# A change to a kernel

A Trainium2 kernel in raw Bass. Each change is traced through the code before it is run; then its result is given, and at the end why.

## The inputs

From the reference program:

~~~python
D_MODEL = 1024
BATCH = 1
SEQ = 128
DEPTH = 2
DEC_BATCH = 1
DEC_SEQ = 512
PAST_LEN = 128
GRID_W = 64
N_DIR = 2
N_ADA = 6
RMS_EPS = 1e-6
N_A_LAYERS = (DEPTH + 1) // 2
N_B_LAYERS = DEPTH // 2
A_HEADS = 8
A_DK = D_MODEL // 16
A_DV = D_MODEL // A_HEADS
A_CHUNK = 64
A_QK = A_HEADS * A_DK
A_V = A_HEADS * A_DV
A_COLS = 2 * A_QK + 2 * A_V + 2 * N_DIR * A_HEADS
B_HEAD_DIM = 64
B_HEADS = D_MODEL // B_HEAD_DIM
B_LORA_W = 64
B_LORA_A = 64
B_LORA_G = 128
B_DECAY_SCALE = 0.606531
B_LN_EPS = 64e-5
D_FF = 128 * ((8 * D_MODEL // 3 + 127) // 128)
N_EXPERTS = 8
TOP_K = 2
D_FF_EXPERT = D_FF // 2
kernel_name = 'bidir_mlstm_rwkv7_prefix_diffusion_step'
~~~

The reference program's inputs, by name, type and shape:

~~~text
x_prompt: float32 [1, 128, 1024]
x_sample: float32 [1, 512, 1024]
state_mlstm_C: float32 [1, 1, 2, 8, 64, 128]
state_mlstm_n: float32 [1, 1, 2, 8, 64]
state_mlstm_m: float32 [1, 1, 2, 8]
state_rwkv_S: float32 [1, 1, 2, 16, 64, 64]
c: float32 [1, 1024]
c_ctx: float32 [1024]
w_ada: float32 [2, 1024, 6144]
b_ada: float32 [2, 6144]
g_norm1: float32 [2, 1024]
g_norm2: float32 [2, 1024]
w_m_in: float32 [1, 1024, 3104]
b_m_in: float32 [1, 3104]
g_m_head: float32 [1, 1024]
w_m_out: float32 [1, 1024, 1024]
mu_rwkv: float32 [1, 6, 1024]
w_rkv: float32 [1, 3, 1024, 1024]
w_decay0: float32 [1, 2, 1024]
w_decay1: float32 [1, 2, 1024, 64]
w_decay2: float32 [1, 2, 64, 1024]
w_iclr0: float32 [1, 2, 1024]
w_iclr1: float32 [1, 2, 1024, 64]
w_iclr2: float32 [1, 2, 64, 1024]
w_gate1: float32 [1, 1024, 128]
w_gate2: float32 [1, 128, 1024]
k_k: float32 [1, 1024]
k_a: float32 [1, 1024]
r_k: float32 [1, 16, 64]
g_ln_x: float32 [1, 1024]
b_ln_x: float32 [1, 1024]
w_rwkv_out: float32 [1, 1024, 1024]
w_ff_gu: float32 [1, 1024, 5632]
w_ff_down: float32 [1, 2816, 1024]
w_router: float32 [1, 1024, 8]
b_router: float32 [1, 8]
w_exp_gu: float32 [1, 8, 1024, 2816]
w_exp_down: float32 [1, 8, 1408, 1024]
g_final: float32 [1024]
~~~

## The kernel

This version passes the check below. Parts that the changes do not touch are left out, as marked.

~~~python
from contextlib import ExitStack
import numpy as np
import concourse.bass as bass
from concourse import mybir
F32 = mybir.dt.float32
ALU = mybir.AluOpType
ACT = mybir.ActivationFunctionType
AX = mybir.AxisListType
P = 128
D = 1024
KT = D // P
LAT, CTX = 512, 128
# ... lines 13 to 16 left out
AH, DK, DV = 8, 64, 128
CH = TOK // P
BH, HD = 16, 64
# ... lines 20 to 28 left out
RING = 3
# ... lines 30 to 38 left out
for _name, _w in (("in_scale", IN_TILES), ("eps", 1), ("ln_eps", 1), ("kk_back", 1), ("ident", 128), ("ones", 128), ("headones", 128), ("headmean", 128), ("center", 128),
                  ("neg0", 128), ("neg1", 128), ("strict0", 128), ("within", 4 * HD), ("off", 6 * HD), ("eye64", HD),
# ... lines 41 to 45 left out
VEC = {}
# ... lines 47 to 53 left out
class Steps:
    def __init__(self, sem, names):
        self.sem, self.names, self.at = sem, names, {n: k + 1 for k, n in enumerate(names)}
        assert len(self.at) == len(names)
        self.next = 0
    def done(self, ins, name):
        assert self.names[self.next] == name, (self.names[self.next], name)
        self.next = (self.next + 1) % len(self.names)
        ins.then_inc(self.sem, 1)
    def wait(self, eng, name, lap=0):
        eng.wait_ge(self.sem, lap * len(self.names) + self.at[name])
# ... lines 65 to 76 left out
def mlstm_steps():
# ... lines 78 to 83 left out
    for n, (c, kind) in enumerate(VK):
# ... lines 85 to 124 left out
LEVELS = (4, 8, 16, 32, 64)
OFF = {2: 0, 4: 1, 8: 2, 16: 3, 32: 4, 64: 5}
UNITS = 2 * C64
PAIRS = (((0, 2, 4, 6), (1, 3, 5, 7)), ((10, 12, 14, 16), (11, 13, 15, 17)), ((8, 18), (9, 19)))
PIECES = [(k, i) for i in range(3) for k in ("GK", "GB")] + [("V", 0)] + [(k, i) for i in range(3) for k in ("KB", "Q", "MV")]
BYACT = ("V", "KB", "Q", "MV")
PREP = {"pe": ["w0", "a0", "w1", "a1", "knorm", "gate", "bonus"],
        "act": ["thw0", "tha0", "sqk", "thw1", "tha1", "knln", "knorm", "e10", "e20", "pend0", "e11", "e21", "pend1", "gate"],
        "dve": ["c0", "f0", "kd0", "kmax", "kk", "b0", "R0", "Q0", "K0", "B0", "c1", "f1", "kd1", "b1", "R1", "Q1", "K1", "B1", "kds", "rk", "rkk", "yb"]}
# ... lines 134 to 140 stand in the diff
        "dve": [n for i in range(3) for n in (f"PT{i}", f"RW{i}")]}
RUN = {"f": [(t, t + 1) for t in range(7)], "b": [(17 - t, 16 - t) for t in range(7)], "cf": [(8, 9), (9, None)], "cb": [(19, 18), (18, None)]}
ROWS = [("f", "b", 0), ("cf", "cb", 0), ("f", "b", 1), ("f", "b", 2), ("cf", "cb", 1)] + [("f", "b", t) for t in range(3, 7)]
CHAIN = {"pe": ["in0"] + [n for k, (fa, bd, t) in enumerate(ROWS) for n in ([f"{fa}{t}", f"{bd}{t}"] if k != 1 else []) + (["cf0", "cb0"] if k == 0 else []) + ([f"in{k + 1}"] if 0 < k < 8 else [])] + ["y"], "act": [f"{fa}{t}" for fa, bd, t in ROWS],
         "dve": [f"{bd}{t}" for fa, bd, t in ROWS]}
LAST = {"pe": ["yc", "var"], "act": ["sq", "ln", "std"], "dve": ["y", "yn", "yg"]}
HT = TOK // 2
# ... lines 148 to 161 left out
def build(nc, A):
    with ExitStack() as ctx:
# ... lines 164 to 180 left out
        PS = ctx.enter_context(nc.psum_tensor("PS", [P, 8, 512], F32))
        psf = PS[:].rearrange("p b n -> p (b n)")
        def cst(name, rows=slice(0, P)):
            a, w = CONST[name]
            return const[rows, a:a + w]
# ... lines 186 to 190 left out
        class Region:
            def __init__(self):
                self.at = 0
            def __call__(self, *shape):
                n = int(np.prod(shape))
                v = arena[:, self.at:self.at + n]
                self.at += n
                assert self.at <= NA, self.at
# ... lines 199 to 214 left out
        vaug_at = r.at
# ... lines 216 to 219 left out
        r.at = vaug_at + ADA_SLOTS * KT * 256 + 2 * 256
# ... lines 221 to 255 left out
        def late_tile(group, q, kt):
            at = late_at[group][q] + kt * 256
            if group == 10 and q == 3 and kt >= SPLIT_KT:
                at = split_at + (kt - SPLIT_KT) * 256
            return arena[:, at:at + 256]
# ... lines 261 to 264 left out
        sums_at = r.at
# ... lines 266 to 273 left out
        r.at = sums_at
# ... lines 275 to 282 left out
        kbt_at = r.at
        KBt = r(UNITS, 2, HD)
        la_at = r.at
        LA = r(UNITS, 2, HD)
        LTm = r(3, UNITS, HD)
        XX = r(UNITS, 2, HD)
        BY = r(UNITS, HD)
# ... lines 290 to 292 left out
        split = r.at
# ... lines 294 to 306 left out
        y_in = lambda j: T7 if j + 1 < KT else T0
        y_normed = lambda j: T6 if j + 1 < KT else T1
        WU = XX
        PT = BY
        first_banks = {"a0": 0, "w1": 2, "a1": 4, "gate": 2}
        prep_out = lambda j, which: psf[:, 512 * first_banks.get(which, 6):][:, 0:TOK] if j == 0 else psf[:, 3072:3072 + TOK]
        chunk_of = lambda u: u % C64
        Barb = lambda hs, u: arena[hs, kbt_at + u * 128 + HD:kbt_at + u * 128 + HD + 2 * (la_at - kbt_at)].rearrange("p (a n) -> p a n", a=2)[:, :, 0:HD]
# ... lines 315 to 320 stand in the diff
            return a[:, 10 * i:10 * i + 8].rearrange("p (k r) n -> p r k n", r=2)
        def bank_pair(b, i, w):
            n = len(PAIRS[i][0])
            return PS[:, b:b + 2, 0:n * w].rearrange("p r (k m) -> p r k m", k=n)
        def eyes(i):
            return cst("eye64").unsqueeze(1).unsqueeze(1).to_broadcast([P, 2, len(PAIRS[i][0]), HD])
        merged = lambda a: a.rearrange("p u a n -> p u (a n)")
        r = Region()
# ... lines 329 to 333 left out
        assert r.at <= split, (r.at, split)
        rkv_t = blocks(arena[:, r.at:], 3)
        assert r.at + 3 * KT // 2 * HT <= split + 3 * TOK
# ... lines 337 to 346 left out
        routed = r.at
# ... lines 348 to 350 left out
        r.at = routed
# ... lines 352 to 402 left out
        masks = Steps(sem("masks"), MASKS)
        inv_pe, inv_act, inv_dve = (Steps(sem(f"inv_{e}"), INV[e]) for e in ("pe", "act", "dve"))
# ... lines 405 to 435 left out
        base, after = {}, []
# ... lines 437 to 455 left out
        LO, HI = slice(0, HT), slice(HT, TOK)
        def seven_bank(k, name, first=0):
            b = (first + 7 * k + SEVEN.index(name)) % 6
# ... lines 459 to 461 left out
        def ffd_bank(p, name):
            return PS[:, (FF_LAST + 7 * p + PRODUCTS.index(name)) % 6, 0:HT]
        def tile_done(eng, name, t):
            eng.wait_ge(tiles_done, t + (base[name] + 1))
        def stream(sp, dram, first, count, width):
            n0 = slab_n["sp"]
            def load(k, slot):
                src = dram[k + first] if isinstance(k, int) else dram[bass.ds(k + first, 1)].rearrange("a p n -> p (a n)")
                sp.dma_start(ring[:, slot, 0:width], src).then_inc(slab_ready[slot], 16)
# ... lines 471 to 489 left out
        def slabs(pe, count, body):
            n0 = slab_n["pe"]
            def one(k, u, lap):
                slot = (n0 + u) % RING
                pe.wait_ge(slab_ready[slot], lap * 16 + 16 * ((n0 + u) // RING + 1))
                body(k, u, slot)
# ... lines 496 to 524 left out
        def _(sp):
# ... lines 526 to 626 left out
            with sp.Fori(0, NE) as e:
                n0 = slab_n["sp"]
                per = 15
                for k in range(per):
                    slot = (n0 + k) % RING
# ... lines 632 to 638 left out
                    sp.dma_start(ring[:, slot, 0:w], src).then_inc(slab_ready[slot], 16)
# ... lines 640 to 644 left out
        def _(pool):
            pool.wait_ge(loaded, 32)
            mpool.done(pool.memset(glow[0:64], 1.0), "ones")
            for d in range(2):
                rows = slice(32 * d, 32 * d + 32)
                heads = cst("ident")[rows, 32 * d:32 * d + AH].unsqueeze(2).to_broadcast([32, AH, 64])
# ... lines 651 to 713 left out
            for j in range(KT):
                off = lambda lv, n: cst("off")[:, OFF[lv] * HD:(OFF[lv] + 1) * HD].unsqueeze(1).to_broadcast([P, n, HD])
                off2 = cst("off")[:, 0:HD].unsqueeze(1).unsqueeze(1)
                if j:
                    inv_pe.wait(pool, "Y162", j - 1)
                    chain_pe.wait(pool, "y", j - 1)
                for i in range(3):
                    gram_dve.wait(pool, f"GB{i}", j)
                    masks.done(pool.tensor_tensor(of_pair(LTm[:, 0], i), of_pair(LA[:, :, 0], i), off2.to_broadcast([P, 2, len(PAIRS[i][0]), HD]), ALU.mult), f"off2{i}")
                    masks.wait(pool, f"off2{i}", j)
                    masks.done(pool.tensor_tensor(of_pair(XX[:, :, 1], i), eyes(i), of_pair(LTm[:, 0], i), ALU.subtract), f"xt{i}")
                for lv in LEVELS:
                    if lv == 16:
                        masks.wait(pool, "xt2", j)
                    if lv >= 16:
                        inv_pe.wait(pool, f"Y{lv // 8}2", j)
                    elif j:
                        inv_pe.wait(pool, f"Y{lv * 8}2", j - 1)
# ... lines 732 to 749 left out
        def _(pe):
# ... lines 751 to 825 left out
            def tokens_wait(name, steps, lap=0):
                if name in ("P5", "P4", "P6", "P7"):
                    steps.wait(pe, {"P5": "T1", "P4": "T4", "P6": "T2", "P7": "T3"}[name], lap)
            def normed(n, name, first):
                at = {"P1": 0, "P2": 4}.get(name)
                if not first or at is None:
                    return None
                return lambda i: normed_wait(pe, n, at + i)
# ... lines 834 to 893 left out
            def scores(u):
                n, hf = u // 2, u % 2
                tok = slice(MGRP[n][1] * P, (MGRP[n][1] + 1) * P)
                for i in range(4):
                    pr, pair = slice(64 * (i % 2), 64 * (i % 2) + 64), 2 * hf + i // 2
# ... lines 899 to 911 left out
            for u in range(NU):
# ... lines 913 to 915 left out
                tok = slice(c * P, (c + 1) * P)
# ... lines 917 to 926 left out
                for i in range(4):
                    pr, pair = slice(64 * (i % 2), 64 * (i % 2) + 64), 2 * hf + i // 2
# ... lines 929 to 950 left out
            for k, n in enumerate(SECOND):
# ... lines 952 to 982 left out
            part_of = lambda i: next(g for g, (a, b) in enumerate(FFD_PARTS) if a <= i < b)
            def ffd_bank_free(p, name):
                i = 7 * p + PRODUCTS.index(name) - 6
# ... lines 986 to 1029 left out
            def lora(k, u, slot):
                w = ring[:, slot, 0:KT * 256].rearrange("p (kt n) -> p kt n", kt=KT)
# ... lines 1032 to 1042 left out
            eye_of = lambda hs: cst("eye64", hs)
# ... lines 1044 to 1049 left out
            def lora_mm(j, which):
                d, kind = int(which[1]), "wa".index(which[0])
                dd = slice(64 * d, 64 * d + 64)
                if which == "w0":
                    pe.wait_ge(l2_in, 16 * j + 16)
                    if j:
                        inv_act.wait(pe, "M2", j - 1)
# ... lines 1057 to 1078 left out
            def piece(j, n):
# ... lines 1080 to 1092 left out
                if kind == "V":
                    for k in range(5):
                        for r in range(2):
                            c = 2 * k + r
                            for h, hs in enumerate(heads):
                                m = pe.matmul(PS[token(c, h), b + r, k * HD:(k + 1) * HD], rkv[j % 2][hs, 2, c * HD:(c + 1) * HD], eye_of(hs), start=True, stop=True)
                if kind == "KB":
                    for k in range(len(PAIRS[i][0])):
                        for w in range(2):
                            for r in range(2):
                                u = PAIRS[i][r][k]
                                for h, hs in enumerate(heads):
                                    m = pe.matmul(PS[token(u, h), b + r, (2 * k + w) * HD:(2 * k + w + 1) * HD], KBf[hs, u, w], eye_of(hs), start=True, stop=True)
                if kind in ("GK", "GB"):
                    prep_dve.wait(pe, "B1" if i else "B0", j)
                    for k in range(len(PAIRS[i][0])):
                        for r in range(2):
                            u = PAIRS[i][r][k]
                            for h, hs in enumerate(heads):
                                m = pe.matmul(PS[token(u, h), b + r, k * P:(k + 1) * P], KBf[hs, u, 0 if kind == "GK" else 1],
                                              QR[hs, u, 0:2 + j % 2:1 + j % 2], start=True, stop=True)
                if kind == "Q":
                    for k in range(len(PAIRS[i][0])):
                        for r in range(2):
                            u = PAIRS[i][r][k]
                            for hs in heads:
                                m = pe.matmul(PS[hs, b + r, k * HD:(k + 1) * HD], QR[hs, u, 0], eye_of(hs), start=True, stop=True)
                if kind == "MV":
                    gram_dve.wait(pe, f"GK{i}", j)
                    gram_act.wait(pe, "V0", j)
                    for k in range(len(PAIRS[i][0])):
                        for r in range(2):
                            u = PAIRS[i][r][k]
                            for h, hs in enumerate(heads):
                                m = pe.matmul(PS[hs, b + r, k * HD:(k + 1) * HD], MA[token(u, h), u, 0], Vt[token(u, h), chunk_of(u)], start=True, stop=True)
                gram_pe.done(m, f"{kind}{i}")
            def first_inverse(j, i):
# ... lines 1130 to 1150 stand in the diff
                    inv_act.wait(pe, f"M{i}", j)
# ... lines 1152 to 1179 stand in the diff
                for k in range(len(PAIRS[i][0])):
                    for r in range(2):
                        u = PAIRS[i][r][k]
                        for h, hs in enumerate(heads):
                            m = pe.matmul(PS[token(u, h), 2 * i + r, k * P:(k + 1) * P], XX[hs, u, 1], QM[hs, u].rearrange("p a n -> p (a n)"), start=True, stop=True)
                post_pe.done(m, f"WU{i}")
            def transition(j, i):
# ... lines 1187 to 1192 left out
                for k in range(len(PAIRS[i][0])):
                    for r in range(2):
                        u = PAIRS[i][r][k]
                        for h, hs in enumerate(heads):
                            m = pe.matmul(PS[hs, b + r, k * P:(k + 1) * P], WU[token(u, h), u, 0], Barb(token(u, h), u), start=True, stop=True)
                post_pe.done(m, f"PR{i}")
            def y_at(hs, u):
                c = u % C64
                return PS[hs, 4 + c % 2, (c // 2) * HD:(c // 2 + 1) * HD]
            def y_inputs(j):
                masks.wait(pe, "Ark", j)
                for c in range(C64):
                    for h, hs in enumerate(heads):
                        pe.matmul(y_at(hs, c), Vt[token(c, h), c], MA[token(c, h), c, 1], start=c < 2, stop=False)
                for u in range(UNITS):
                    for h, hs in enumerate(heads):
                        m = pe.matmul(y_at(hs, u), WU[token(u, h), u, 1], LA[token(u, h), u, 1], start=False, stop=False)
                post_pe.done(m, "end")
            def state_inputs(j, n):
                fa, bd, t = ROWS[n]
                for run in ((fa, bd) if RUN[fa][t][0] % 2 or n == 1 else (bd, fa)):
# ... lines 1214 to 1217 left out
                    for h, hs in enumerate(heads):
                        pe.matmul(PS[hs, 2 + q, 0:HD], KBt[token(u, h), u, 0], Vt[token(u, h), chunk_of(u)], start=True, stop=False)
                    for h, hs in enumerate(heads):
                        m = pe.matmul(PS[hs, 2 + q, 0:HD], KBt[token(u, h), u, 1], WU[token(u, h), u, 1], start=False, stop=first)
# ... lines 1222 to 1225 left out
            def chain_step(j, n):
                fa, bd, t = ROWS[n]
                chain_pe.wait(pe, f"in{n}", j)
                for q, run in enumerate((fa, bd)):
# ... lines 1230 to 1232 left out
                    for hs in heads:
                        m = pe.matmul(PS[hs, 2 + q, 0:HD], PT[hs, u], St[hs, u], start=False, stop=True)
                    chain_pe.done(m, f"{run}{t}")
            def y_state(u):
                for hs in heads:
                    m = pe.matmul(y_at(hs, u), St[hs, u], QR[hs, u, 1 + par], start=False, stop=u in (10, 7))
# ... lines 1239 to 1244 left out
                piece(0, n)
                if n == 9:
                    bonus(0)
            for j in range(KT):
                nxt = j + 1 < KT
                par = j % 2
                gram_dve.wait(pe, "GB2", j)
# ... lines 1252 to 1259 stand in the diff
                    for i in range(3):
                        correction(j, lv, i)
                    if nxt and lv < 16:
                        lora_mm(j + 1, {4: "a0", 8: "a1"}[lv])
                    for i in range(3):
                        double(j, lv, i)
                    if nxt and lv == 4:
# ... lines 1267 to 1282 left out
                for n, (fa, bd, t) in enumerate(ROWS):
# ... lines 1284 to 1334 left out
            for c in range(CH):
                m = pe.transpose(PS[:, 2, c * NE:(c + 1) * NE], logit_rows[0:NE, c * P:(c + 1) * P], cst("ident", slice(0, NE))[:, 0:NE])
# ... lines 1337 to 1364 left out
            with pe.If(dense):
                pe.wait_ge(hnt_ready, 2 * CH)
                pe.wait_ge(comb_ready, 1)
                for e in range(NE):
                    pe.wait_ge(free["cb"], e + 1)
                    for c in range(CH):
                        m = pe.matmul(acc(e % 3)[:, c * P:(c + 1) * P], comb_w[:, c, e:e + 1].to_broadcast([P, P]), cst("ident"),
# ... lines 1372 to 1374 left out
                with pe.Fori(0, NE) as e:
                    for k in range(15):
                        slot = (n0 + k) % RING
                        pe.wait_ge(slab_ready[slot], e * 80 + 16 * ((n0 + k) // RING + 1))
                        if k < ET:
                            w = ring[:, slot, 0:KT * 256].rearrange("p (kt n) -> p kt n", kt=KT)
                        else:
                            w = ring[:, slot, :].rearrange("p (kt n) -> p kt n", kt=ET)
# ... lines 1383 to 1409 left out
            with pe.Else():
                def products(e):
                    for k in range(15):
                        slot = (n0 + k) % RING
                        pe.wait_ge(slab_ready[slot], e * 80 + 16 * ((n0 + k) // RING + 1))
                        if k < ET:
                            w = ring[:, slot, 0:KT * 256].rearrange("p (kt n) -> p kt n", kt=KT)
# ... lines 1417 to 1424 left out
                        else:
                            w = ring[:, slot, :].rearrange("p (kt n) -> p kt n", kt=ET)
# ... lines 1427 to 1450 left out
                with pe.Fori(1, NE) as e:
                    pe.wait_ge(xg_in, e * 32 + 32)
                    for i in range(4):
                        if i == 2:
                            pe.wait_ge(yo_dve, e * 2 + 2)
                        for t in range(2):
                            b0 = t * 256
                            kts = slice((2 * i + t) * P, (2 * i + t + 1) * P)
                            pe.transpose(PS[:, (1, 2, 6, 7)[i], b0:b0 + P], xg[:, 0, kts], cst("ident"))
                            m = pe.transpose(PS[:, (1, 2, 6, 7)[i], b0 + P:b0 + CAP], xg[0:CAP - P, 1, kts],
                                             cst("ident", slice(0, CAP - P))[:, 0:CAP - P])
# ... lines 1462 to 1482 left out
        def _(act):
            def norm_a(n, buf, done=None, at=0):
                for kt in range(KT):
                    if done:
                        act.wait_ge(done, at + kt + 1)
# ... lines 1488 to 1499 left out
            def copy_rows(group, bank):
# ... lines 1501 to 1503 left out
                act.activation(ada_rows[:, group % 2], PS[:, bank, 0:256], ACT.Copy).then_inc(ada_copied, 1)
            copy_rows(0, 0)
            copy_rows(1, 1)
            def copy_late(group):
                act.wait_ge(ada_used, group + 1)
                act.activation(late_rows[group], late_bank[group], ACT.Copy).then_inc(ada_copied, 1)
            def norm_b(n, buf, layer, which):
                for kt in range(KT):
                    act.wait_ge(norm_x, 8 * n + kt + 1)
                    for s, (lo, hi) in enumerate(HALVES[0:1] if kt in BY_VECTOR[n] else HALVES):
# ... lines 1514 to 1518 left out
            R = slice(0, 64)
# ... lines 1520 to 1540 left out
            def finish_in(k):
                for n in (2 * k, 2 * k + 1):
                    in_dve.wait(act, "C22" if n % 2 else "C12", k)
                    if n < 18:
                        act.activation(z[:, n], z[:, n], ACT.Copy, scale=DK ** -0.5).then_inc(in_fin, 1)
# ... lines 1546 to 1562 left out
            for n, (c, kind) in enumerate(VK):
                if kind != "k":
                    mpe.wait(act, f"T{n}")
                    dst = vaug[:, c, 4 * int(kind[1]):4 * int(kind[1]) + 4, 0:DV]
                    mact.done(act.activation(dst, PS[:, n % 4, :].rearrange("p (h n) -> p h n", h=4), ACT.Copy), f"T{n}")
            finish_in(IN_SLABS - 1)
            def square_rows(n):
                c = MGRP[n][1]
                mpool.wait(act, f"add{2 * n + 1}")
                if n != SECOND[0]:
                    mdve.wait(act, f"ms{SECOND[SECOND.index(n) - 1]}")
# ... lines 1574 to 1592 left out
            def residual_laps(n, buf, pe_steps, act_steps, dve_steps, u, tiles):
                for k in range(4):
# ... lines 1595 to 1597 left out
                    act_steps.done(act.activation(u[0], seven_bank(k, "P1"), ACT.Copy), "c1")
# ... lines 1599 to 1609 left out
            halves = (slice(0, HT), slice(HT, TOK))
            for k in range(FT):
# ... lines 1612 to 1614 left out
                ffg_act.done(act.activation(ff_u[0], seven_bank(k, "P1"), ACT.Copy), "c1")
                for n, after_c in enumerate(("C11", "C12")):
# ... lines 1617 to 1619 left out
            for p in range(4):
# ... lines 1621 to 1623 left out
                ffd_act.done(act.activation(c1d, ffd_bank(p, "P1"), ACT.Copy), "c1")
# ... lines 1625 to 1630 left out
            for n in (1, 2, 5, 3):
                on, an = neg[n]
                act.activation(on, an, ACT.Copy, scale=-1.0).then_inc(xx_act, 1)
            act.wait_ge(zero_stored, 64)
            def store_pair(k):
                for m, name in enumerate(("C12", "C22")):
                    slot = 2 * (k % 2) + m
                    rk_dve.wait(act, name, k)
                    act.dma_start(A["rkv_s"][2 * (k % 4) + m, :, k // 4, :], stage[:, slot]).then_inc(stored[slot], 16)
            for k in range(12):
# ... lines 1641 to 1643 left out
                rk_act.done(act.activation(rkv_u[0], seven_bank(k, "P1"), ACT.Copy), "c1")
# ... lines 1645 to 1648 left out
            for t, fn in enumerate((ACT.Tanh, ACT.Copy, ACT.Sigmoid)):
# ... lines 1650 to 1672 left out
            def chunk_ends(j, d):
                prep_act.wait(act, f"e1{d}", j)
                k = 0 if d else 63
                prep_act.done(act.activation(pend[:, j % 2, d * C64:(d + 1) * C64].unsqueeze(2),
                                             T5.rearrange("p (c n) -> p c n", c=C64)[:, :, k:k + 1], ACT.Copy), f"pend{d}")
            def gate(j):
                prep_pe.wait(act, "gate", j)
                prep_dve.wait(act, "b1", j)
                prep_act.done(act.activation(gk[:, j], prep_out(j, "gate"), ACT.Copy), "gate")
            def piece(j, n):
# ... lines 1683 to 1691 left out
                elif kind == "KB":
                    dst, src = of_pair(merged(KBt), i), bank_pair(b, i, P)
                else:
                    dst, src = of_pair(QM[:, :, int(kind == "MV")], i), bank_pair(b, i, HD)
                gram_act.done(act.activation(dst, src, ACT.Copy), f"{kind}{i}")
            def sides(j):
                for i in range(3):
                    n = len(PAIRS[i][0])
                    inv_pe.wait(act, f"M{i}", j)
                    inv_act.done(act.activation(of_pair(XX[:, :, 1], i)[:, 1], PS[:, 6 + i % 2, 0:n * HD].rearrange("p (k m) -> p k m", k=n), ACT.Copy), f"M{i}")
            def doubled(j, lv):
# ... lines 1703 to 1709 stand in the diff
                run, bd, t = ROWS[n]
                u, to = RUN[run][t]
                chain_pe.wait(act, f"{run}{t}", j)
                chain_act.done(act.activation(So[:, 0] if to is None else St[:, to], PS[:, 2, 0:HD], ACT.Copy, scale=pend[:, j % 2, u:u + 1]), f"{run}{t}")
            rates(0, 0)
            key_square(0)
            rates(0, 1)
# ... lines 1717 to 1724 left out
            for j in range(KT):
# ... lines 1726 to 1747 left out
                for i in range(3):
                    post_pe.wait(act, f"WU{i}", j)
                    post_act.done(act.activation(of_pair(merged(WU), i), bank_pair(2 * i, i, P), ACT.Copy, scale=-1.0), f"WU{i}")
# ... lines 1751 to 1753 left out
                for n, (fa, bd, t) in enumerate(ROWS):
# ... lines 1755 to 1772 left out
            for n in range(2 * CH):
                act.wait_ge(hnt_t, n + 1)
                act.activation(hnt[:, n // 2, (n % 2) * 512:(n % 2) * 512 + 512], PS[:, 3 + n % 5, :], ACT.Copy).then_inc(hnt_ready, 1)
# ... lines 1776 to 1779 left out
            with act.If(dense):
                credit(act, free["cb"], 3)
                for e in range(NE):
                    act.wait_ge(cb_full, e + 1)
                    act.activation(cb[:, e], acc(e % 3), ACT.Copy).then_inc(free["cb"], 1)
# ... lines 1785 to 1789 left out
            with act.Else():
# ... lines 1791 to 1800 left out
                def expert(e, last):
                    for i in (0, 2):
                        act.wait_ge(xg_t, e * 4 + (i + 1))
                        src = PS[:, (1, 2, 6, 7)[i], :].rearrange("p (t n) -> p t n", t=2)[:, :, 0:CAP]
                        act.activation(xe[:, 2 * i:2 * i + 2], src, ACT.Copy).then_inc(xe_act, 1)
# ... lines 1806 to 1812 left out
                    for o in range(4):
                        tile_done(act, "moe", e * 30 + (2 * ET + 2 * o))
                        act.activation(yf[:, 2 * o], PS[:, 4, 0:CAP], ACT.Copy).then_inc(yf_act, 1)
                    for half in range(2):
# ... lines 1817 to 1819 left out
                        act.activation(yo[:, 0, half * 512:half * 512 + 512], PS[:, 4 + half, :], ACT.Copy).then_inc(yo_act, 1)
# ... lines 1821 to 1828 left out
                def first_row(c):
                    act.wait_ge(gathered[c], 32)
                    act.activation(hnt[:, c], hnt[:, c], ACT.Copy, scale=p1[:, c:c + 1]).then_inc(weighted, 1)
# ... lines 1832 to 1848 left out
        def _(dve):
# ... lines 1850 to 1877 left out
            link(dve.tensor_tensor(db_in[:].unsqueeze(2), b_pairs[:, :, 1:2], b_pairs[:, :, 0:1], ALU.subtract))
            for kt in range(1, KT - 2):
                add_square(0, hn, kt)
            def sums_ahead(n, k, pe_steps, sums):
# ... lines 1882 to 1887 left out
                sums.done(dve.tensor_tensor(a21, a11, a21, ALU.subtract), "S3")
                sums.done(dve.tensor_tensor(fourth_sum(n), a12, a11, ALU.add), "S4a")
                sums.wait(dve, "S4a", k)
                sums.done(dve.tensor_tensor(fourth_sum(n), fourth_sum(n), first_sum(n), ALU.subtract), "S4")
            def second_sum(n, k, pe_steps, sums):
# ... lines 1893 to 1895 left out
                sums.done(dve.tensor_tensor(a11, first_sum(n), a11, ALU.subtract), "S2")
            def token_sums(src, tok, steps, lap, first_k, pe_steps):
# ... lines 1898 to 1900 left out
                steps.done(dve.tensor_tensor(tok[0], b12, b11, ALU.subtract), "T1")
                steps.wait(dve, "T1", lap)
                steps.done(dve.tensor_tensor(tok[1], b22, tok[0], ALU.subtract), "T2")
                steps.wait(dve, "T2", lap)
                steps.done(dve.tensor_tensor(tok[2], b21, tok[1], ALU.subtract), "T4")
                steps.done(dve.tensor_tensor(b12, b22, b12, ALU.subtract), "T3")
# ... lines 1907 to 2158 left out
            mdve.done(dve.tensor_tensor(rows_of_heads(9), rows_of_heads(9), ms[:, MGRP[9][1]].unsqueeze(2).to_broadcast([P, AH, DV]), ALU.mult), "hn9")
            dve.sem_inc(mods_ready, 1)
            dve.wait_ge(og_ready, 8)
            for k, n in enumerate(SECOND):
# ... lines 2163 to 2171 left out
            def ffd_sums(p):
# ... lines 2173 to 2181 left out
                fds.done(dve.tensor_tensor(S2d, S1d, w1[:, 0], ALU.subtract), "S2")
                fds.done(dve.tensor_tensor(w2[:, 0], w1[:, 0], w2[:, 0], ALU.subtract), "S3")
                fds.wait(dve, "S2", p)
                fds.done(dve.tensor_tensor(S4d, w1[:, 1], S2d, ALU.subtract), "S4")
# ... lines 2186 to 2189 left out
            for k in range(FT):
# ... lines 2191 to 2199 left out
                for n, part in enumerate((LO, HI)):
# ... lines 2201 to 2208 left out
            for g, (a, b) in enumerate(FFD_PARTS):
                b11, b12, b21, b22 = (hid_pair[:, a:b, n // 2, (LO, HI)[n % 2]] for n in range(4))
                fdt.done(dve.tensor_tensor(T1d[:, a:b], b12, b11, ALU.subtract), f"T1{g}")
                fdt.wait(dve, f"T1{g}")
                fdt.done(dve.tensor_tensor(T2d[:, a:b], b22, T1d[:, a:b], ALU.subtract), f"T2{g}")
                fdt.wait(dve, f"T2{g}")
                fdt.done(dve.tensor_tensor(T4d[:, a:b], b21, T2d[:, a:b], ALU.subtract), f"T4{g}")
                fdt.done(dve.tensor_tensor(b12, b22, b12, ALU.subtract), f"T3{g}")
            bank = lambda name: ffd_bank(p, name)
            for p in range(4):
                done = lambda name, i: ffd_dve.done(i, name)
                self_wait = lambda name, lap=p: ffd_dve.wait(dve, name, lap)
# ... lines 2221 to 2255 left out
            def shift(pair):
                normed_wait(dve, 2, 3 if pair < 2 else KT - 1)
                for n in ((0, 4), (1,), (2, 5), (3,))[pair]:
                    (o, a, b), (on, an) = sub[n], neg[n]
                    dve.tensor_tensor(o, a, b, ALU.subtract).then_inc(xx_ready, 1)
# ... lines 2261 to 2276 left out
            for k in range(12):
                slot = 2 * (k % 2)
                second_sum(RK0 + k, k, rk_pe, rk_sums)
                if k > 1:
                    dve.wait_ge(stored[slot], 16 * (k // 2))
                    dve.wait_ge(stored[slot + 1], 16 * (k // 2))
                first_column(k, stage[:, slot], rkv_u, rk_pe, rk_act, rk_dve)
# ... lines 2284 to 2289 left out
                other_blocks(k, stage[:, slot], stage[:, slot + 1], rkv_u, rk_pe, rk_dve)
# ... lines 2291 to 2299 left out
            half = lambda d: slice(d * C64, (d + 1) * C64)
            def log_decay(j, d):
# ... lines 2302 to 2307 left out
                rev = slice(None, None, -1) if d else slice(None)
# ... lines 2309 to 2323 left out
            def features(j, d):
# ... lines 2325 to 2334 left out
                to, frm, edge = (slice(0, HD - 1), slice(1, HD), slice(HD - 1, HD)) if d else (slice(1, HD), slice(0, HD - 1), slice(0, 1))
# ... lines 2336 to 2352 left out
            def piece(j, n):
# ... lines 2354 to 2359 left out
                src, dst = bank_pair(piece_bank(n), i, P), of_pair(merged(MA if kind == "GK" else LA), i)
                if i == 2:
                    m = within.unsqueeze(1).to_broadcast([P, 2, 2, P])
                else:
                    m = within[:, i:i + 1].unsqueeze(1).to_broadcast([P, 2, 4, P])
                gram_dve.done(dve.tensor_tensor(dst, src, m, ALU.mult), f"{kind}{i}")
            def carry(j, n):
                fa, run, t = ROWS[n]
                u, to = RUN[run][t]
                chain_pe.wait(dve, f"{run}{t}", j)
                chain_dve.done(dve.tensor_scalar(So[:, 1] if to is None else St[:, to], PS[:, 3, 0:HD], pend[:, j % 2, u:u + 1], None, ALU.mult), f"{run}{t}")
            def corrected(j, lv):
                for i in range(3):
# ... lines 2373 to 2379 stand in the diff
            features(0, 0)
            log_decay(0, 1)
            rate(0, 1)
            features(0, 1)
            for n in range(len(PIECES)):
                piece(0, n)
            bonus_keys(0)
            bonus(0)
            for j in range(KT):
# ... lines 2389 to 2407 left out
                for i in range(3):
                    post_pe.wait(dve, f"PR{i}", j)
                    src = bank_pair((6, 0, 6)[i], i, P)
                    rr = of_pair(QR[:, :, 1 + j % 2], i)
                    post_dve.done(dve.tensor_tensor(of_pair(PT, i), eyes(i), src[:, :, :, 0:HD], ALU.add), f"PT{i}")
# ... lines 2413 to 2418 left out
                for n, (fa, bd, t) in enumerate(ROWS):
# ... lines 2420 to 2441 left out
            cd = cst("code").unsqueeze(1).to_broadcast([P, CH, NE])
# ... lines 2443 to 2445 left out
            link(dve.tensor_tensor(lg, PS[:, 2, 0:CH * NE].rearrange("p (c e) -> p c e", c=CH),
                                   br.unsqueeze(1).to_broadcast([P, CH, NE]), ALU.add))
            wide_ = lambda a: a.unsqueeze(2).to_broadcast([P, CH, NE])
            def top(src, mx, oh):
                link(dve.tensor_reduce(mx, src, AX.X, ALU.max))
                link(dve.tensor_tensor(eq, src, wide_(mx), ALU.is_equal))
                link(dve.tensor_tensor(eq, eq, cd, ALU.mult))
                link(dve.tensor_reduce(e12, eq, AX.X, ALU.max))
# ... lines 2454 to 2460 left out
            link(dve.tensor_tensor(e12, mx2, mx1, ALU.subtract))
# ... lines 2462 to 2465 left out
            for k, oh in enumerate((oh1, oh2)):
                link(dve.tensor_tensor(eq, oh, row_of, ALU.mult))
                link(dve.tensor_reduce(rows_f[:, k], eq, AX.X, ALU.add))
            link(dve.tensor_reduce(over, PS[:, 1, 0:NE], AX.X, ALU.max))
# ... lines 2470 to 2514 left out
            with dve.Else():
# ... lines 2516 to 2534 left out
                def scaled(c):
                    cols = slice(c * P, (c + 1) * P)
# ... lines 2537 to 2546 left out
                def added(c):
                    cols, s = slice(c * P, (c + 1) * P), int(c * P >= LAT)
# ... lines 2549 to 2572 left out
def constants():
# ... lines 2574 to 2578 left out
    eye = (p == f)
    put("ident", eye)
# ... lines 2581 to 2586 left out
    put("center", eye - same / HD)
# ... lines 2588 to 2591 left out
    put("eye64", s_ == t_)
# ... lines 2593 to 2608 left out
def layout(i):
# ... lines 2610 to 2638 left out
    S = a["state_rwkv_S"][0, 0].reshape(2, KT, 2, HD, HD)
# ... lines 2640 to 2642 left out
    def put(name, val):
        at, w = VEC[name]
# ... lines 2645 to 2652 left out
    at = VEC["m0"][0]
# ... lines 2654 to 2663 left out
    S = r["S_out"].reshape(KT, 2, HD, 2, HD).transpose(3, 0, 1, 4, 2)
# ... lines 2665 to 2667 left out
def declare(nc, arrays):
    A = {n: nc.dram_tensor(f"in_{n}", a.shape, F32, kind="ExternalInput").ap() for n, a in arrays.items()}
    A.update({n: nc.dram_tensor(n, s, F32, kind="ExternalOutput").ap() for n, s in OUTS.items()})
    A["rows"] = nc.dram_tensor("expert_rows", (NE * CAP, D), F32, kind="Internal").ap()
# ... lines 2672 to 2681 left out
~~~

## The check

Each version is built for the chip and then run in the instruction-level simulator with its race detector on. The run must end, and the outputs must be finite and agree with the reference within bounds. A version can fail by a data race, a semaphore race, a deadlock, NaN or inf, wrong values, a read of memory that it has not written, or a refusal by the build. The simulator fills memory that was never written with NaN and refuses most reads of bytes that still belong to an earlier tile.

## Change 1, to the kernel above

~~~diff
--- before.py
+++ after.py
@@ -134,7 +134,7 @@
 GRAM = {"pe": [f"{k}{i}" for k, i in PIECES], "act": [f"{k}{i}" for k, i in PIECES if k in BYACT],
         "dve": [f"{k}{i}" for k, i in PIECES if k not in BYACT]}
 MASKS = [n for i in range(3) for n in (f"off2{i}", f"xt{i}")] + ["off4", "off8", "Ark", "off16", "off32", "off64"]
-INV = {"pe": [f"{ph}{i}" for ph in ("Y2", "M") for i in range(3)] + [n for lv in LEVELS for n in [f"Y{lv}{i}" for i in range(3)] + [f"{ph}{lv}{i}" for i in range(3) for ph in ("XZ" if lv < 64 else "Z")]],
+INV = {"pe": [f"{ph}{i}" for i in range(3) for ph in ("M", "Y2")] + [n for lv in LEVELS for n in [f"Y{lv}{i}" for i in range(3)] + [f"{ph}{lv}{i}" for i in range(3) for ph in ("XZ" if lv < 64 else "Z")]],
        "act": [f"M{i}" for i in range(3)] + [f"Z{lv}{i}" for lv in LEVELS for i in range(3)],
        "dve": [f"Y{lv}{i}" for lv in (2,) + LEVELS for i in range(3)]}
 POST = {"pe": [f"WU{i}" for i in range(3)] + [f"PR{i}" for i in range(3)] + ["end"], "act": [f"WU{i}" for i in range(3)],
@@ -315,6 +315,19 @@
         heads = (slice(0, HD), slice(HD, P))
         token = lambda u, h: heads[h ^ (u % 2)]
         piece_bank = lambda n: 6 * (n % 2)
+        turns_side = lambda i, k: int(k >= len(PAIRS[i][0]) // 2)
+        def inverse_at(i, k, h, lap):
+            return heads[h ^ (turns_side(i, k) & lap % 2)]
+        def by_turns(i):
+            n = len(PAIRS[i][0])
+            return [(k, r) for m in range(n // 2) for r in range(2) for k in (m, m + n // 2)]
+        def halves_of(i, lap):
+            n = len(PAIRS[i][0])
+            return [(slice(0, n // 2), False), (slice(n // 2, n), True)] if lap % 2 else [(slice(0, n), False)]
+        def turned_units(a, i):
+            if i == 2:
+                return a.rearrange("p (d c) n -> p d c n", d=2)[:, :, 8:10]
+            return a[:, 10 * i:10 * i + 8].rearrange("p (t s) n -> p t s n", t=2)
         def of_pair(a, i):
             if i == 2:
                 return a.rearrange("p (d c) n -> p d c n", d=2)[:, :, 8:10].rearrange("p k r n -> p r k n")
@@ -1130,21 +1143,21 @@
                 masks.wait(pe, f"off2{i}", j)
                 if j and i:
                     (last_act.wait(pe, "ln", j - 1) if i == 1 else last_dve.wait(pe, "yn", j - 1))
+                masks.wait(pe, f"xt{i}", j)
+                if i == 2:
+                    inv_act.wait(pe, "M0", j)
                 for k in range(len(PAIRS[i][0])):
                     for r in range(2):
                         u = PAIRS[i][r][k]
                         for h in range(2):
                             ts = token(u, h)
                             m = pe.matmul(PS[ts, 2 * i + r, k * HD:(k + 1) * HD], LTm[ts, 0, u], eye_of(ts), start=True, stop=True)
+                        if r == 0:
+                            v = PAIRS[i][1][k]
+                            for h, hs in enumerate(heads):
+                                moved = pe.matmul(PS[hs, 6 + i % 2, k * HD:(k + 1) * HD], eye_of(token(v, h)), XX[token(v, h), v, 1], start=True, stop=True)
+                inv_pe.done(moved, f"M{i}")
                 inv_pe.done(m, f"Y2{i}")
-            def change_sides(j, i):
-                masks.wait(pe, f"xt{i}", j)
-                if i == 2:
-                    inv_act.wait(pe, "M0", j)
-                for k, u in enumerate(PAIRS[i][1]):
-                    for h, hs in enumerate(heads):
-                        m = pe.matmul(PS[hs, 6 + i % 2, k * HD:(k + 1) * HD], eye_of(token(u, h)), XX[token(u, h), u, 1], start=True, stop=True)
-                inv_pe.done(m, f"M{i}")
             def correction(j, lv, i):
                 if lv == 4:
                     inv_dve.wait(pe, f"Y2{i}", j)
@@ -1152,28 +1165,38 @@
                 else:
                     inv_act.wait(pe, f"Z{lv // 2}{i}", j)
                 masks.wait(pe, f"off{lv}", j)
+                lap = LEVELS.index(lv)
                 for k in range(len(PAIRS[i][0])):
                     for r in range(2):
                         u = PAIRS[i][r][k]
-                        for h, hs in enumerate(heads):
-                            m = pe.matmul(PS[hs, 2 * i + r, k * HD:(k + 1) * HD], LTm[token(u, h), OFF[lv] % 3, u], XX[token(u, h), u, 0], start=True, stop=True)
+                        b = 2 * i + (r ^ (turns_side(i, k) & lap % 2))
+                        for h in range(2):
+                            m = pe.matmul(PS[inverse_at(i, k, h, lap), b, k * HD:(k + 1) * HD], LTm[token(u, h), OFF[lv] % 3, u], XX[token(u, h), u, 0], start=True, stop=True)
                 inv_pe.done(m, f"Y{lv}{i}")
             def double(j, lv, i):
                 inv_dve.wait(pe, f"Y{lv}{i}", j)
-                if lv < 64:
-                    for k in range(len(PAIRS[i][0])):
-                        for r in range(2):
+                lap, n = LEVELS.index(lv), len(PAIRS[i][0])
+                if lv == 64:
+                    for r in range(2):
+                        for k in range(n):
                             u = PAIRS[i][r][k]
-                            for h, hs in enumerate(heads):
-                                m = pe.matmul(PS[token(u, h), 2 * i + r, k * P:k * P + HD], XX[hs, u, 1], BY[hs, u], start=True, stop=True)
-                    inv_pe.done(m, f"X{lv}{i}")
-                for r in range(2):
-                    if r and lv < 64:
-                        inv_pe.wait(pe, f"X{lv}{i}", j)
-                    for k in range(len(PAIRS[i][0])):
+                            for hs in heads:
+                                m = pe.matmul(PS[hs, 2 * i + r, k * P + HD:(k + 1) * P], BY[hs, u], XX[hs, u, 1], start=True, stop=True)
+                    inv_pe.done(m, f"Z{lv}{i}")
+                    return
+                for k in range(n):
+                    for r in range(2):
                         u = PAIRS[i][r][k]
-                        for hs in heads:
-                            m = pe.matmul(PS[hs, 2 * i + r, k * P + HD:(k + 1) * P], BY[hs, u], XX[hs, u, 1], start=True, stop=True)
+                        b = 2 * i + (r ^ (turns_side(i, k) & lap % 2))
+                        for h in range(2):
+                            at = inverse_at(i, k, h, lap)
+                            m = pe.matmul(PS[token(u, h), b, k * HD:(k + 1) * HD], XX[at, u, 1], BY[at, u], start=True, stop=True)
+                inv_pe.done(m, f"X{lv}{i}")
+                for k, r in by_turns(i):
+                    u, slot = PAIRS[i][r][k], 2 * (k % (n // 2)) + r
+                    for h in range(2):
+                        at = inverse_at(i, k, h, lap)
+                        m = pe.matmul(PS[inverse_at(i, k, h, lap + 1), 2 * i + turns_side(i, k), 256 + slot * HD:256 + (slot + 1) * HD], BY[at, u], XX[at, u, 1], start=True, stop=True)
                 inv_pe.done(m, f"Z{lv}{i}")
             def solve(j, i):
                 inv_act.wait(pe, f"Z64{i}", j)
@@ -1252,8 +1275,6 @@
                 gram_act.wait(pe, "MV2", j)
                 for i in range(3):
                     first_inverse(j, i)
-                for i in range(3):
-                    change_sides(j, i)
                 if nxt:
                     lora_mm(j + 1, "w0")
                 for lv in LEVELS:
@@ -1703,7 +1724,10 @@
                 for i in range(3):
                     inv_pe.wait(act, f"Z{lv}{i}", j)
                     if lv < 64:
-                        inv_act.done(act.activation(of_pair(merged(XX), i), bank_pair(2 * i, i, P), ACT.Copy), f"Z{lv}{i}")
+                        for ks, swapped in halves_of(i, LEVELS.index(lv)):
+                            act.activation(of_pair(XX[:, :, 0], i)[:, ::-1 if swapped else 1, ks], bank_pair(2 * i, i, HD)[:, :, ks], ACT.Copy)
+                        n = len(PAIRS[i][0]) * HD
+                        inv_act.done(act.activation(turned_units(XX[:, :, 1], i), PS[:, 2 * i:2 * i + 2, 256:256 + n].rearrange("p t (s m) -> p t s m", m=HD), ACT.Copy), f"Z{lv}{i}")
                     else:
                         inv_act.done(act.activation(of_pair(XX[:, :, 1], i), bank_pair(2 * i, i, P)[:, :, :, HD:P], ACT.Copy), f"Z{lv}{i}")
             def carry(j, n):
@@ -2373,7 +2397,10 @@
                     inv_pe.wait(dve, f"Y{lv}{i}", j)
                     if lv == 2 and i == 0 and j:
                         chain_pe.wait(dve, "y", j - 1)
-                    inv_dve.done(dve.tensor_tensor(of_pair(XX[:, :, 0] if lv == 2 else BY, i), eyes(i), bank_pair(2 * i, i, HD), ALU.subtract), f"Y{lv}{i}")
+                    for ks, swapped in halves_of(i, LEVELS.index(lv) if lv > 2 else 0):
+                        eye = cst("eye64").unsqueeze(1).unsqueeze(1).to_broadcast([P, 2, ks.stop - ks.start, HD])
+                        m = dve.tensor_tensor(of_pair(XX[:, :, 0] if lv == 2 else BY, i)[:, ::-1 if swapped else 1, ks], eye, bank_pair(2 * i, i, HD)[:, :, ks], ALU.subtract)
+                    inv_dve.done(m, f"Y{lv}{i}")
             log_decay(0, 0)
             rate(0, 0)
             key_max(0)
~~~

### Trace

1. Inventory.
 - INV["pe"] reorders the first six names to M0, Y20, M1, Y21, M2, Y22.
 - The helper hunk adds turns_side, inverse_at, by_turns, halves_of and turned_units.
 - first_inverse absorbs change_sides (banks 6 and 7), and the old function and its loop go.
 - correction and double choose partition half and bank by lap. X moves to columns 0:256 and Z to 256:512, and the PE wait on X goes.
 - ACT `doubled` splits one copy into two or three, and DVE `corrected` becomes one or two subtracts.

2. Step order. In first_inverse, `inv_pe.done(moved, f"M{i}")` precedes `inv_pe.done(m, f"Y2{i}")`, matching the list. The last trip issues m for r=0, then two moved, then m for r=1, so moved is older than the last m. The TensorE page has MATMULs completing in program order, so M0 is value 1 and Y20 is value 2. The level names X0, Z0, X1, Z1, X2, Z2 and Z-only at 64 still match the calls, so the assert in `done` holds.

3. Removed block and moved waits. change_sides waited for `xt{i}` and, for i=2, `M0`. Both waits now stand in first_inverse ahead of any moved. Bank 6 (M0), 7 (M1) and 6 (M2) follow `gram_act.wait(pe, "MV2", j)`, whose piece, index 15, was in banks 6 and 7. M0 now precedes the "ln" and "yn" waits of the previous lap. Those stand before banks 2,3 and 4,5, and the banks of yc and var are in left-out lines. No printed line puts them in 6. Could waiting for ACT's M0 before Y22 form a cycle? ACT's `sides` needs only PE's M0, already issued. ACT's lines before it are left out, and nothing printed makes them need Y22.

4. Pool. off16 reuses LTm slot 0 (OFF 3 % 3 = 0) after waiting for Y22, now value 6 of the lap. All Y2 reads of slot 0 are complete at that point. Waits on Y42, Y82, Y162, Y322 and Y642 keep their values, since six names still precede the levels.

5. Row tiles in the merged loop. m writes bank 2i+r with row half equal to column half. moved has odd v, so token(v,h)=heads[h^1] and it writes bank 6 or 7 from the opposite row half, always. Each bank quadrant sees one row tile, so the PSUM warning about different row tiles is respected. lora_mm("w0") at j+1 waits for M2 of lap j, which now comes no later relative to it.

6. Correction. Let s=turns_side, q=s&lap%2. Output half c=h^q, bank bit b=r^q, row half h^r. Hence row=c^b for every unit. Example lap 1, i=0, k=2, r=0 (u=4), h=0: half 1, bank 1, row 0. Next r=1 (u=5), h=0: half 1, bank 0, row 1. Both obey the rule, so a turned and an unturned unit never bring two row tiles to one quadrant.

7. Does dropping the X wait create a row-tile collision between X and Z? X has output half h^r, row h^q, bank r^q, so row=c^b. Z has bank s, row h^(s&lap), output h^(s&(lap+1)). For s=0, row=c in bank 0. For s=1 exactly one of lap and lap+1 is odd, so row=c^1 in bank 1. Again row=c^b. X and Z agree in every bank quadrant, so the removed wait protected a conflict that the new placement cannot produce. Their columns are disjoint, and every matmul has start=True with no accumulation, so cleared bits lose nothing.

8. DVE addressing. Lap 1, i=0: halves_of gives slice(0,2) plain and slice(2,4) swapped. Source bank b in the second half holds r=1-b, and destination `[:, ::-1]` maps b to r=1-b. BY lands in partition half inverse_at(lap), where double reads `BY[at, u]`. For i=2 the slices are 0:1 and 1:2. The eye shape is [P,2,1,64], equal to both. At lv 2 and at 4, 16 and 64 (laps 0, 2, 4) there is one plain piece. Negative steps already appear in `rev`. One operand is PSUM fp32 and the other SBUF, which is legal.

9. ACT addressing. X source columns k*64 and the reversed destination follow step 8, and the output half is token(u,h), where correction reads `XX[token(u, h), u, 0]`. For Z, slot=2*(k%2)+r in bank s. turned_units maps (t,s) to unit 10i+4t+slot, so k=3, r=1 gives 4+3=7=PAIRS[0][1][3]. For i=2, t=k and slot=r give 8, 9, 18 and 19. Source columns are 256:512, or 256:384 for i=2. All were written by Z.

10. Lap parity through the levels. `sides` leaves side 1 at heads[h], which lap 0 reads. Z at lap 0 writes the half for lap 1, and so on. Z at lv 32 (lap 3) writes the half for lap 4, which is heads[h] again. The lv 64 double reads `BY[hs, u]` and `XX[hs, u, 1]` and writes k*P+HD, which ACT copies from HD:P. It writes with row=c in both banks, but it waits for DVE's Y64, which follows completion of the correction matmuls. solve then waits for Z64.

11. Unsignalled earlier instructions. ACT's X copies carry no increment, only the last Z copy does, and DVE's first piece likewise. Could PE read XX[:, :, 0] before the first copy lands? The PSUM page makes these queues strict FIFO, and the Vector page says that the next op does not start until the pipe empties. The pieces write disjoint bytes and none reads another's, so the same-engine read-after-write warning does not arise. The skill does not say outright that a later completion covers the earlier one. This is the residual risk.

12. Reuse. correction at the next level waits for ACT's Z, after its read of columns 0:512. DVE rewrites BY after Y{lv}, later in PE order than the previous X and Z. ACT overwrites XX after Z, so PE's reads of both sides have finished. ACT, DVE and PE take turns on each bank pair.

13. Weighing. No count, bank, half or slot disagrees. The riskiest new access is the concurrent X and Z writing in one bank without the wait, closed by `2 * i + turns_side(i, k)` together with `inverse_at(i, k, h, lap + 1)`, which keep row=c^b. Smaller risks are bank 6 written before the previous lap's "ln" wait and the single increment over several ACT or DVE pieces. The forecast is that the version passes.

Verdict before the run: it passes the check (chance of passing: 83 in 100).

### Result

The version passed the check. It also gave the right result on a Trainium2 chip.

## Why change 1 passed

A near version failed with a data race:

~~~text
PsumBankConflict: PSUM bank conflict (core 0): DVE READ(PS) and the earlier PE WRITE(PS) both use PSUM bank 1, partitions 0-31, and nothing orders them: the earlier instruction is PE instruction #2941 and engine DVE is only synchronized with PE instructions through #2939.
Prior Instruction I-4847 :  PE Matmult out=[dt.float32@PS_set+704:[[4096, 64], [1, 64]]] in=[dt.float32@const_set+1693:[[3047, 64], [1, 64]], dt.float32@arena_set+14528:[[34560, 64], [1, 64]]] start_tensor_calc=True stop_tensor_calc=True tile_size=(64, 64) tile_position=(0, 0)  update:S[inv_pe]++1
[cut]
~~~

From that version to this one:

~~~diff
--- before.py
+++ after.py
@@ -135,5 +135,5 @@
         "dve": [f"{k}{i}" for k, i in PIECES if k not in BYACT]}
 MASKS = [n for i in range(3) for n in (f"off2{i}", f"xt{i}")] + ["off4", "off8", "Ark", "off16", "off32", "off64"]
-INV = {"pe": [f"{ph}{i}" for i in range(3) for ph in ("Y2", "M")] + [n for lv in LEVELS for n in [f"Y{lv}{i}" for i in range(3)] + [f"{ph}{lv}{i}" for i in range(3) for ph in ("XZ" if lv < 64 else "Z")]],
+INV = {"pe": [f"{ph}{i}" for i in range(3) for ph in ("M", "Y2")] + [n for lv in LEVELS for n in [f"Y{lv}{i}" for i in range(3)] + [f"{ph}{lv}{i}" for i in range(3) for ph in ("XZ" if lv < 64 else "Z")]],
        "act": [f"M{i}" for i in range(3)] + [f"Z{lv}{i}" for lv in LEVELS for i in range(3)],
        "dve": [f"Y{lv}{i}" for lv in (2,) + LEVELS for i in range(3)]}
@@ -1157,6 +1157,6 @@
                             for h, hs in enumerate(heads):
                                 moved = pe.matmul(PS[hs, 6 + i % 2, k * HD:(k + 1) * HD], eye_of(token(v, h)), XX[token(v, h), v, 1], start=True, stop=True)
+                inv_pe.done(moved, f"M{i}")
                 inv_pe.done(m, f"Y2{i}")
-                inv_pe.done(moved, f"M{i}")
             def correction(j, lv, i):
                 if lv == 4:
~~~

The place most easily broken is the merged loop of `first_inverse`. The last `moved` is issued at k=3, r=0 (k=1, r=0 for i=2), and two more `m` matmuls follow for r=1. A semaphore counts increments, not names, so the first to complete must be named first. `inv_pe.done(moved, f"M{i}")` before `inv_pe.done(m, f"Y2{i}")`, with `for ph in ("M", "Y2")`, makes M0 value 1 and Y20 value 2. The TensorE page has MATMULs complete in program order, so value 2 covers both banks.

The near version named Y2 first. `moved`, the older instruction, then supplied value 1, which DVE took for Y20. The message fits: DVE is synchronized through #2939, while PE #2941 is unordered. Offset 704 is bank 1, column 192, so r=1, k=3, u=7, h=1: the last `m`. #2939 is likely the last `moved`. `Steps.done` did not object, because list and calls agreed with each other in both versions. The rule comes from the code (`Steps`) with that skill page; the message shows the unordered pair.

For the dropped X wait, X, Z and corrections below level 64 all keep row = column XOR bank bit, so no bank quadrant gets two row tiles.

The trace in hindsight. The forecast was right. Step 2 decides it: `moved` is older than the last `m`, so M0 takes 1 and Y20 takes 2, exactly what the near version reversed. The closing step nevertheless ranked the X and Z placement as riskiest. Step 12 is false in "after its read of columns 0:512" for i=2, where ACT reads 0:128 and 256:384. Step 11 quotes the Vector page's empty-pipe sentence without its limit: the page adds that a next op that is not held starts earlier, so that sentence alone does not order the pieces. The pass settles, for the simulator, step 11's doubt about the unsignalled first pieces and step 3's about bank 6; the chip run shows only a right result there. Step 3 rested partly on left-out lines for the banks of `yc` and `var` and for ACT's earlier waits.

To carry over. When two matmul groups that increment one counting semaphore are interleaved, check that the step names follow the issue order of the instructions that carry the increments; an assert comparing only names with calls does not check this.
